# A change to a kernel

A Trainium2 kernel in raw Bass. Each change is traced through the code before it is run; then its result is given, and at the end why.

## The inputs

From the reference program:

~~~python
D_MODEL = 1024
BATCH = 1
SEQ = 512
DEPTH = 2
DEC_BATCH = 8
DEC_SEQ = 4
PAST_LEN = 4096
PAGE_SIZE = 128
D_FF = 2816
ML_HEADS = 4
ML_DK = 128
ML_DV = D_MODEL // ML_HEADS
GLA_HEADS = 4
GLA_DK = 128
GLA_DV = D_MODEL // GLA_HEADS
GLA_RANK = 16
GLA_TAU = 16.0
LRU_WIDTH = D_MODEL
LRU_BLOCKS = 8
LRU_BW = LRU_WIDTH // LRU_BLOCKS
LRU_C = 8.0
CONV_W = 4
CHUNK = 64
N_BRANCH = 3
EPS = 1e-6
ML_QK = ML_HEADS * ML_DK
GLA_QK = GLA_HEADS * GLA_DK
SPLITS = (ML_QK, ML_QK, D_MODEL, D_MODEL, 2 * ML_HEADS, GLA_QK, GLA_QK, D_MODEL, D_MODEL, GLA_RANK, LRU_WIDTH, LRU_WIDTH, N_BRANCH * D_MODEL)
D_IN = ML_QK * 2 + D_MODEL * 2 + 2 * ML_HEADS + GLA_QK * 2 + D_MODEL * 2 + GLA_RANK + LRU_WIDTH * 2 + N_BRANCH * D_MODEL
kernel_name = 'hybrid_mlstm_gla_rglru_macaron_step'
F32 = jnp.float32
~~~

The reference program's inputs, by name, type and shape:

~~~text
x_prompt: float32 [1, 512, 1024]
x_sample: float32 [8, 4, 1024]
state_mlstm_C: float32 [2, 8, 4, 256, 128]
state_mlstm_n: float32 [2, 8, 4, 128]
state_mlstm_m: float32 [2, 8, 4]
state_gla_S: float32 [2, 8, 4, 128, 256]
state_lru_h: float32 [2, 8, 1024]
state_lru_conv: float32 [2, 8, 3, 1024]
norm_ffn1: float32 [2, 1024]
w_ffn1_in: float32 [2, 1024, 5632]
w_ffn1_out: float32 [2, 2816, 1024]
norm_mix: float32 [2, 1024]
w_in: float32 [2, 1024, 11288]
b_ml_if: float32 [2, 8]
g_ml_norm: float32 [2, 1024]
w_gla_lr2: float32 [2, 16, 512]
b_gla_gate: float32 [2, 512]
g_gla_norm: float32 [2, 1024]
w_conv: float32 [2, 4, 1024]
b_conv: float32 [2, 1024]
w_lru_a: float32 [2, 8, 128, 128]
b_lru_a: float32 [2, 1024]
w_lru_i: float32 [2, 8, 128, 128]
b_lru_i: float32 [2, 1024]
lru_lambda: float32 [2, 1024]
w_out: float32 [2, 1024, 1024]
norm_ffn2: float32 [2, 1024]
w_ffn2_in: float32 [2, 1024, 5632]
w_ffn2_out: float32 [2, 2816, 1024]
norm_final: float32 [1024]
~~~

## The kernel

This version passes the check below. Parts that the changes do not touch are left out, as marked.

~~~python
from contextlib import ExitStack
import concourse.bass as bass
from concourse import mybir
F32 = mybir.dt.float32
F32R = mybir.dt.float32r
I32 = mybir.dt.int32
ALU = mybir.AluOpType
ACT = mybir.ActivationFunctionType
ds = bass.ds
P = 128
D = 1024
KT = D // P
DEPTH = 2
T = 512
SEQS, TS = 8, 4
NS = SEQS * TS
N = T + NS
HALF = N // 2
FF = 2816
HEADS = 4
DK = 128
DV = D // HEADS
C = 128
NC = T // C
EPS = 1e-6
NEG = -1e30
LEVELS = [64, 32, 16, 8, 4, 2, 1]
NL = len(LEVELS)
SM = DV + P
NLS = 2
FF_HALVES = [12, 10]
assert sum(FF_HALVES) * P == FF
W_SLOT = 2048
FFN_BLOCKS = sum(FF_HALVES) + 2 * KT
FFN_TILES = 2 * sum(FF_HALVES) + 2 * KT
HEAD_BLOCKS, HEAD_TILES = 4, 8
LRU_BLOCKS, LRU_TILES = 3, 6
MIX_BLOCKS = 2 * HEADS * HEAD_BLOCKS + KT // 2 * LRU_BLOCKS
GATE_TILES = 2
MIX_TILES = GATE_TILES + 2 * HEADS * HEAD_TILES + KT // 2 * LRU_TILES
OUT_BLOCKS, OUT_TILES = KT // 2, KT
BLK_MIX = FFN_BLOCKS
BLK_OUT = BLK_MIX + MIX_BLOCKS
BLK_FFN2 = BLK_OUT + OUT_BLOCKS
LAYER_BLOCKS = BLK_FFN2 + FFN_BLOCKS
TILE_MIX = FFN_TILES
TILE_OUT = TILE_MIX + MIX_TILES
TILE_FFN2 = TILE_OUT + OUT_TILES
LAYER_TILES = TILE_FFN2 + FFN_TILES
V_MIX, V_FFN2, V_NEXT, V_GML, V_GGLA = 0, 8, 16, 24, 32
V_CONV, V_BCONV, V_BA, V_BI, V_LAM, V_BGLA = 40, 72, 80, 88, 96, 104
V_COLS = 108
V_FIRST = DEPTH * V_COLS
V_ALL = V_FIRST + KT
GATE_W = KT * P
STORES = 2 + HEADS * 3 + HEADS * 2 + 4
def spread(ap, dim, n):
    shape = list(ap.shape)
    shape[dim] = n
    return ap.broadcast_to(shape)
class Chain:
    def __init__(self, eng, sem, ready):
        self.eng, self.sem, self.ready, self.n = eng, sem, ready, 0
        self.spare = eng.alloc_register(f"{sem.name}_spare")
        eng.reg_mov(self.spare, 1)
    def hold(self):
        self.eng.reg_alu(self.spare, self.spare, 1, ALU.max)
    def end(self):
        self.eng.wait_ge(self.ready, self.spare)
    def restart(self):
        self.hold()
        self.eng.sem_clear(self.sem)
        self.n = 0
    def link(self, ins):
        self.n += 1
        ins.then_inc(self.sem, 1)
        self.eng.wait_ge(self.sem, self.n)
CONST_LOADS = 21
def trunk(nc, x_T, w_up1, w_down1, w_mix, w_gates, w_o, w_up2, w_down2, vec, b_if, w_lr2, w_ra, w_ri, consts, level_masks,
          m0, c0, n0, s0, h0, conv0, o_y, o_pc, o_pm, o_ps, o_ph, o_pconv,
          o_sc, o_sn, o_sm, o_ss, o_sh, o_sconv, rows_dram):
    with ExitStack() as ctx:
        def sb(name, shape, dt=F32, where=ctx):
            return where.enter_context(nc.sbuf_tensor(name, shape, dt))
        def sem(name):
            return ctx.enter_context(nc.semaphore(name))
        x = sb("x", [P, KT, N])
        xh = sb("xh", [P, KT, N], F32R)
        xl = sb("xl", [P, KT, N], F32R)
        stage = sb("stage", [P, 2, W_SLOT])
        wh = sb("wh", [P, 2, W_SLOT], F32R)
        wl = sb("wl", [P, 2, W_SLOT], F32R)
        V = sb("vectors", [P, V_ALL])
        ones = sb("ones", [P, P])
        ident = sb("ident", [P, P])
        eps_t = sb("eps_t", [P, 1])
        one_t = sb("one_t", [P, 1])
        zero_t = sb("zero_t", [P, 1])
        acc = sb("acc", [P, N])
        sq = sb("sq", [P, N])
        xg = sb("xg", [P, N])
        sd = sb("sd", [P, N])
        rstd = sb("rstd", [P, N])
        sdT = sb("sdT", [P, 5])
        rstdT = sb("rstdT", [P, 5])
        c8 = sb("c8", [P, DEPTH * KT])
        nc8 = sb("nc8", [P, DEPTH * KT])
        masks = sb("masks", [P, NL, P], I32)
        neg_p = sb("neg_p", [P, P])
        neg_s = sb("neg_s", [NS, NS])
        seqm = sb("seqm", [P, SEQS])
        seq0 = sb("seq0", [P, SEQS])
        wSs = sb("wSs", [P, NS])
        pick = sb("pick", [P, 2, NS])
        reset = sb("reset", [P, N])
        bif = sb("bif", [HEADS, DEPTH, 2])
        m0t = sb("m0t", [HEADS, DEPTH, SEQS])
        t8 = sb("t8", [P, SEQS])
        m_out = sb("m_out", [HEADS, 1 + SEQS])
        ff = ExitStack()
        hh = sb("hh", [P, FF_HALVES[0], N], F32R, ff)
        hl = sb("hl", [P, FF_HALVES[0], N], F32R, ff)
        gwh, gwl = (t[:, FF_HALVES[1]:FF_HALVES[0], :].rearrange("p t n -> p (t n)")[:, 0:GATE_W] for t in (hh, hl))
# ... lines 124 to 130 left out
        heads = ExitStack()
        qT = sb("qT", [P, N], where=heads)
        kT = sb("kT", [P, N], where=heads)
        qs = sb("qs", [P, N], where=heads)
        val = sb("val", [P, NC + 1, DV + P], where=heads)
        seven = sb("seven", [P, NL, N], where=heads)
        wS = sb("wS", [P, N], where=heads)
        Kw = sb("Kw", [P, NC, P], where=heads)
        Kf = sb("Kf", [P, P], where=heads)
        w1 = sb("w1", [P, 1], where=heads)
        K4 = sb("K4", [P, P], F32R, heads)
# ... lines 142 to 144 left out
        CS = sb("CS", [P, SEQS, DV], where=heads)
# ... lines 146 to 173 left out
        def psum(name, shape):
            return ctx.enter_context(nc.psum_tensor(name, shape, F32))
        pair = [psum("stream_a", [P, 2, 512]), psum("stream_b", [P, 2, 512])]
        Q = psum("mix", [P, 4, 512])
        const_loaded = sem("const_loaded")
        x_loaded = [sem("x_loaded_0"), sem("x_loaded_1")]
        vec_loaded = sem("vec_loaded")
# ... lines 181 to 205 left out
        dve_chain, act_chain = sem("dve_chain"), sem("act_chain")
# ... lines 207 to 220 left out
        b_fac, b_ring, b_took = sem("b_factors"), sem("b_ring_full"), sem("b_ring_took")
# ... lines 222 to 232 left out
        glr = xg[64:80, :]
        kh, bc, eb = sq, acc, sd
        rr, aa = sd, (sq, xg)
        first_sq = (sq, xg)
        def halves(ap):
            return ap.rearrange("p (a b) -> p a b", a=2)
        def banks(p):
            return p[:, :, 0:HALF]
        block = ctx.enter_context(nc.Block())
        @block.sync
        def _(sp):
            sp.dma_start(V[:], vec).then_inc(vec_loaded, 16)
            sp.dma_start(x[:, KT // 2:KT, :], x_T[:, KT // 2:KT, :]).then_inc(x_loaded[1], 16)
            def load(n, slot, src):
                sp.wait_ge(split_done, n + 1)
                width = src.shape[1]
                sp.dma_start(stage[:, slot, 0:width], src).then_inc(block_loaded[slot], 16)
            def ffn(L, first, w_up, w_down, gates=False):
                n = L * LAYER_BLOCKS + first
# ... lines 252 to 281 left out
        def _(pool):
            pool.memset(eps_t[:], EPS)
            pool.memset(zero_t[:], 0.0)
            pool.memset(wSs[:], 0.0)
            pool.memset(seq0[:], 0.0)
            pool.memset(pick[:], 0.0)
            pool.memset(one_t[:], 1.0).then_inc(split_done, 2)
            pool.memset(rstdT[:], 1.0).then_inc(tile_done, 2)
            pool.memset(sdT[:], 1.0).then_inc(init_done, 1)
            pool.wait_ge(x_loaded[1], 16)
            col = 0
            for dst, rows, copies in ((ident, P, 1), (ones, P, 1), (neg_p, P, 1), (neg_s, NS, 1),
                                      (seqm, NS, P // NS), (reset, P, 1)):
                width = dst.shape[1]
                for g in range(copies):
                    pool.dma_start(dst[g * rows:(g + 1) * rows, :],
                                   consts[0:rows, col:col + width]).then_inc(const_loaded, 16)
                if dst is seqm:
                    pool.wait_ge(init_done, 1)
                    pool.dma_start(seq0[0:NS, :], consts[0:NS, col:col + width]).then_inc(const_loaded, 16)
                col += width
            for s_ in range(SEQS):
                g, h, tok = s_ % 4, s_ // 4, s_ * TS
                pool.dma_start(pick[g * NS:(g + 1) * NS, h, tok:tok + TS],
                               consts[0:NS, tok:tok + TS]).then_inc(const_loaded, 16)
            pool.dma_start(masks[:], level_masks).then_inc(const_loaded, 16)
            pool.dma_start(bif[:], b_if).then_inc(const_loaded, 16)
            pool.dma_start(m0t[:], m0).then_inc(const_loaded, 16)
        @block.tensor
        def _(pe):
            def three_pass(out, lhs, rhs, first, last):
                (lh, ll), (rh, rl) = lhs, rhs
                for a, b, f, z in ((lh, rh, first, False), (ll, rh, False, False), (lh, rl, False, last)):
                    mm = [pe.matmul(out(h), a(h), b(h), start=f, stop=z) for h in range(2)]
                return mm[-1]
            def block_ready(n):
                pe.wait_ge(split_done, n + 3)
            def tile(t, slot, k_tiles, width, col, act=(xh, xl), weights=(wh, wl), late=None, fresh=None,
                     count=1, ks=None):
                p = pair[slot]
                ks = ks or range(k_tiles)
# ... lines 323 to 336 left out
            def norm_squares():
                pe.wait_ge(const_loaded, 16 * CONST_LOADS)
                for h in range(2):
                    mm = pe.matmul(Q[:, h, 0:HALF], ones[:], acc[:, h * HALF:(h + 1) * HALF], start=True, stop=True)
                return mm
            def ffn_in_block(L, n, t, j, norm=None):
                block_ready(n)
                tile(t, 0, KT, 2 * P, 0, weights=(wh[:, j], wl[:, j]), fresh=norm)
                if norm is not None:
                    pe.wait_ge(acc_ready, norm)
                    norm_squares().then_inc(norm_sum, 1)
                tile(t + 1, 1, KT, 2 * P, P, weights=(wh[:, j], wl[:, j]))
            def ffn(L, first, first_tile, h_base, norm):
                n = L * LAYER_BLOCKS + first
                t = L * LAYER_TILES + first_tile
                hd = L * (2 * sum(FF_HALVES)) + h_base
                for half, tiles in enumerate(FF_HALVES):
                    start = 0
                    if half == 0:
                        for j in range(2):
                            ffn_in_block(L, n + j, t + 2 * j, j, norm if j == 0 else None)
                        start = 1
                    with pe.Fori(start, tiles // 2) as i:
# ... lines 360 to 368 left out
            def value_tiles(t, j):
                for which, starts in enumerate(([c * C for c in range(NC)], [N - C])):
                    pe.wait_ge(tile_free, t + which + 1)
                    for c, tok in enumerate(starts):
                        out = pair[which][:, c // 2, c % 2 * DV:(c % 2 + 1) * DV]
                        for k in range(KT):
                            for a, b, f, z in ((xh, wh, k == 0, False), (xl, wh, False, False),
                                               (xh, wl, False, k == KT - 1)):
                                mm = pe.matmul(out, a[:, k, tok:tok + C], b[:, j, k * DV:(k + 1) * DV],
                                               start=f, stop=z)
                    mm.then_inc(tile_done, 1)
            def pair_block(n, t, j, after_first=None, inside=((), ())):
                block_ready(n)
                for e in range(2):
                    done = 0
                    for k, between in inside[e]:
                        tile(t + e, e, KT, 2 * P, e * P, weights=(wh[:, j], wl[:, j]), ks=range(done, k))
                        between()
                        done = k
                    tile(t + e, e, KT, 2 * P, e * P, weights=(wh[:, j], wl[:, j]), ks=range(done, KT))
                    if after_first and e == 0:
                        after_first()
            def gate_block(L):
                pe.wait_ge(gate_split, L + 1)
                tile(L * LAYER_TILES + (TILE_MIX + 1), 1, KT, P, 0, weights=(gwh, gwl), count=GATE_TILES,
                     fresh=L * (3 * KT) + 2 * KT)
                pe.wait_ge(acc_ready, L * (3 * KT) + 2 * KT)
                norm_squares()
                for c in range(NC + 1):
                    tok = c * C if c < NC else N - C
                    mm = pe.matmul(Q[:, 2, c:c + 1], acc[:, tok:tok + C], ones[:, 0:1], start=True, stop=True)
                mm.then_inc(norm_sum, 1)
            def state_reads(b_, done):
                for s_ in range(SEQS):
                    g, h = s_ % 4, s_ // 4
                    mm = pe.matmul(Q[g * NS:(g + 1) * NS, b_, h * DV:(h + 1) * DV], qs[:, T:N], CS[:, s_, :],
                                   start=True, stop=True)
                mm.then_inc(done, 1)
            def sample_states(b_, v, out_col):
                for h in range(2):
                    c0_ = h * DV + v * P
                    mm = pe.matmul(Q[:, b_, out_col:out_col + NS], hsq[:, 0, c0_:c0_ + P], pick[:, h, :],
                                   start=False, stop=h == 1, skip_group_check=True)
                return mm
            def sample_updates(pair_, b_, done):
                for e in range(2):
                    mm = pe.matmul(Q[:, b_, e * DV:(e + 1) * DV], Kws[:, 2 * pair_ + e, :], V4[:],
                                   start=True, stop=True)
                mm.then_inc(done, 1)
            def column_sum(src, b_, done):
                for h in range(2):
                    mm = pe.matmul(Q[:, b_ + h, 0:HALF], ones[:], src[:, h * HALF:(h + 1) * HALF], start=True, stop=True)
                mm.then_inc(done, 1)
            def mlstm_head(L, i, first=False):
                B = L * HEADS + i
# ... lines 424 to 439 left out
                pe.transpose(Q[0:NS, 2, NS:NS + P], kT[:, sm], ident[:])
                mm = pe.matmul(Q[0:NS, 2, 0:NS], kT[:, sm], qT[:, sm], start=True, stop=True)
                if first:
                    pe.wait_ge(a_row, L + 1)
                    for c in range(NC + 1):
                        row = merged[0:HEADS, 3, :]
                        m = C if c < NC else NS
                        mm = pe.matmul(Q[0:m, 2, 200 + c * HEADS:200 + (c + 1) * HEADS], row[:, c * C:c * C + m],
                                       ident[0:HEADS, 0:HEADS], start=True, stop=True)
                mm.then_inc(a_scores, 1)
                def updates():
                    pe.wait_ge(a_kw, B + 1)
                    for c in range(NC):
                        pe.matmul(Q[:, c, 0:DV + P], Kw[:, c, :], val[:, c, :], start=True, stop=True).then_inc(a_u, 1)
                def sample_out(v):
                    pe.matmul(Q[:, 3, SM + v * NS:SM + (v + 1) * NS], val[:, NC, v * P:(v + 1) * P],
                              wSs[:], start=True, stop=False, skip_group_check=True)
                    if v < 2:
                        sample_states(3, v, SM + v * NS)
                def reads():
                    pe.wait_ge(a_cs, B * 32 + 32)
                    pe.wait_ge(a_c, B * NC + NC)
                    state_reads(3, a_rd)
                pair_block(n + 2, t + 4, 0, updates, ((), ((KT - 2, reads),)))
                def over_chunks(v):
                    vs = slice(v * P, (v + 1) * P)
                    for c in range(NC):
                        sl = slice(c * C, (c + 1) * C)
                        mm = pe.matmul(Q[:, v, sl], val[:, c, vs], wS[:, sl], start=True, stop=c == 0)
                        if c:
                            mm = pe.matmul(Q[:, v, sl], Cst[:, c - 1, vs], qs[:, sl], start=False, stop=True)
                    return mm
                over_chunks(2)
                pe.wait_ge(a_rows_read, B + 1)
# ... lines 474 to 476 left out
                pe.matmul(Q[:, 3, SM + 2 * NS:SM + 3 * NS], ones[:], qn[:], start=False, stop=True,
                          skip_group_check=True)
                pe.matmul(Q[:, 3, SM + 3 * NS:SM + 3 * NS + SEQS], Kf[:], seq0[:],
                          start=True, stop=True).then_inc(a_den, 1)
                over_chunks(0)
                over_chunks(1).then_inc(a_out, 1)
                def mean():
                    pe.wait_ge(a_h, B + 1)
                    column_sum(wS, 0, a_mean)
                    pe.wait_ge(a_keys, B + 1)
                    sample_updates(0, 2, a_us)
                    sample_updates(1, 3, a_us)
                def third():
                    pe.wait_ge(head_samples, taken + 1)
                    sample_updates(2, 2, a_us)
# ... lines 492 to 496 left out
            def decays(B, b_):
                pe.wait_ge(b_lr, B * 16 + 16)
                for h in range(2):
                    mm = pe.matmul(Q[:, b_ + h, 0:HALF], lr2[64:80, :], xg[64:80, h * HALF:(h + 1) * HALF],
                                   start=True, stop=True)
                mm.then_inc(b_z, 1)
            def gla_head(L, i, first=False, last=False):
                B = L * HEADS + i
                n = L * LAYER_BLOCKS + i * HEAD_BLOCKS + (BLK_MIX + HEADS * HEAD_BLOCKS)
                t = L * LAYER_TILES + i * HEAD_TILES + (TILE_MIX + GATE_TILES + HEADS * HEAD_TILES)
                if first:
                    pe.wait_ge(root_done, L * (2 * HEADS) + HEADS + 1 + i)
                    decays(B, 0)
                pair_block(n, t, 0)
                block_ready(n + 1)
                value_tiles(t + 2, 1)
                sm = slice(T, N)
                def ring(r):
                    if r >= 4:
                        pe.wait_ge(b_took, B * 10 + (r - 3))
                    return r % 4
                def scores():
                    pe.wait_ge(b_fac, B + 1)
                    pe.wait_ge(root_done, L * (2 * HEADS) + HEADS + 1 + i)
                    for r in range(NL + 1):
                        q = ring(r)
                        for c in range(NC):
                            sl = slice(c * C, (c + 1) * C)
                            lhs, rhs = (kT[:, sl], qT[:, sl]) if r == 0 else (seven[:, r - 1, sl], seven[:, r - 1, sl])
                            mm = pe.matmul(Q[:, q, sl], lhs, rhs, start=True, stop=True)
                        mm.then_inc(b_ring, 1)
                    q = ring(NL + 1)
                    for c in range(NC):
                        sl = slice(c * C, (c + 1) * C)
                        mm = pe.transpose(Q[:, q, sl], kh[:, sl], ident[:])
                    mm.then_inc(b_ring, 1)
                    q = ring(NL + 2)
                    pe.transpose(Q[0:NS, q, P:2 * P], kh[:, sm], ident[:])
                    pe.matmul(Q[0:NS, q, 0:NS], kT[:, sm], qT[:, sm], start=True, stop=True)
                    for e in range(NLS):
                        lv = seven[:, NL - NLS + e, sm]
                        mm = pe.matmul(Q[0:NS, q, (e + 1) * NS:(e + 2) * NS], lv, lv, start=True, stop=True)
                    mm.then_inc(b_ring, 1)
                pair_block(n + 2, t + 4, 0, scores)
                pe.wait_ge(b_took, B * 10 + 10)
                for c in range(NC):
                    pe.matmul(Q[:, c, 0:DV], Kw[:, c, :], val[:, c, 0:DV], start=True, stop=True).then_inc(b_u, 1)
                def chunk_outputs(v):
                    vs = slice(v * P, (v + 1) * P)
                    for c in range(NC):
                        sl = slice(c * C, (c + 1) * C)
                        mm = pe.matmul(Q[:, v, sl], val[:, c, vs], wS[:, sl], start=True, stop=c == 0)
                        if c:
                            mm = pe.matmul(Q[:, v, sl], Cst[:, c - 1, vs], qs[:, sl], start=False, stop=True)
                    return mm
                def outputs():
                    pe.wait_ge(b_c, B * NC + NC)
                    if not last:
                        decays(B + 1, 2)
                    chunk_outputs(0)
# ... lines 557 to 578 left out
            def lru_pair(L, i, j2):
# ... lines 580 to 582 left out
                def gates(j):
                    if j2 == 0 and j == 0:
                        pe.wait_ge(l_w, L * 64 + i * 32 + 32)
                    pe.wait_ge(l_xc, pr * 2 + (j + 1))
                    pe.wait_ge(l_sig, pr * 2 + (j + 1))
                    for w_, b_ in ((wra, 0), (wri, 2)):
                        for h in range(2):
                            mm = pe.matmul(Q[:, b_ + h, 0:HALF], w_[:, 2 * j2 + j, :], xc[:, j, h * HALF:(h + 1) * HALF],
                                           start=True, stop=True)
                    mm.then_inc(l_ri, 1)
                s0_ = j2 % 2
                pair_block(n, t, s0_)
                pair_block(n + 1, t + 2, 1 - s0_, lambda: gates(0))
                gates(1)
                pair_block(n + 2, t + 4, s0_)
            with pe.Fori(0, DEPTH) as L:
                ffn(L, 0, 0, 0, L * (3 * KT) + KT)
# ... lines 600 to 623 left out
        def _(act):
            chain = Chain(act, act_chain, init_done)
            act.dma_start(x[:, 0:KT // 2, :], x_T[:, 0:KT // 2, :]).then_inc(x_loaded[0], 16)
            act.wait_ge(init_done, 1)
            def ln_1p_exp_neg_abs(dst, src, done):
                chain.link(act.activation(dst, src, ACT.Abs))
                chain.link(act.activation(dst, dst, ACT.Exp, scale=-1.0))
                act.activation(dst, dst, ACT.Ln, bias=one_t[0:dst.shape[0], :]).then_inc(done, 1)
            def split_hi(nh, slot, through, width):
                act.wait_ge(block_loaded[slot], nh * 16 + 16)
                act.wait_ge(tile_done, through + 3)
                act.activation(wh[:, slot, 0:width], stage[:, slot, 0:width], ACT.Copy).then_inc(hi_done, 1)
            def high_part(m, g_col):
                act.activation(xh[:, m, :], x[:, m, :], ACT.Copy, scale=V[:, ds(g_col, 1)]).then_inc(xh_ready, 1)
# ... lines 638 to 648 left out
            def decay_rates():
                for l in range(DEPTH):
                    ln_1p_exp_neg_abs(c8[:, l * KT:(l + 1) * KT],
                                      V[:, l * V_COLS + V_LAM:l * V_COLS + V_LAM + KT], c8_in)
            def norm_root(k, tokens_too=False):
                act.wait_ge(norm_sum, k + 1)
                if tokens_too:
                    act.activation(sdT[:], Q[:, 2, 0:NC + 1], ACT.Sqrt, bias=eps_t[:], scale=1.0 / D)
                act.activation(halves(sd[:]), banks(Q[:, 0:2]), ACT.Sqrt, bias=eps_t[:],
                               scale=1.0 / D).then_inc(sd_ready, 1)
            def tile_taken(t):
                act.wait_ge(tile_free, t + 3)
            def squares(t, m, g_col):
                tile_taken(t)
                high_part(m, g_col)
                act.activation(sq[:], x[:, m, :], ACT.Square).then_inc(sq_ready, 1)
# ... lines 665 to 669 left out
                    def up(i, width):
                        for j in range(2):
                            tj = i * 4 + (t + 2 * j)
                            tile_taken(tj)
                            act.activation(sg[:], gs[:], ACT.Silu).then_inc(silu_done, 1)
                            split_hi(i + (nh + 1), j, tj + 1, width)
# ... lines 676 to 685 left out
                    def down(i, width):
                        for j in range(2):
                            if half == 1:
                                squares(i * 2 + (t + j), i * 2 + j, g_col + i * 2 + j)
                            if width:
                                split_hi(i + (nh + 1), j, i * 2 + (t + j), width)
# ... lines 692 to 695 left out
            def gate_tiles(t):
                for v in range(2):
                    if v:
                        yield
                    tile_taken(t + v)
                    act.activation(Gm[:, v, :], tg[:], ACT.Sigmoid).then_inc(gate_act, 1)
                for v in range(2):
                    yield
                    tile_taken(t + 2 + v)
                    act.activation(tg[:], tg[:], ACT.Sigmoid).then_inc(gate_act, 1)
            def head_root():
                act.activation(halves(hsq[:, 1, :]), banks(Q[:, 0:2]), ACT.Sqrt, bias=eps_t[:],
                               scale=1.0 / DV).then_inc(root_done, 1)
            def load_rows(i):
                act.dma_start(RB[:, 0:3, :].rearrange("p a b -> p (a b)"),
                              spread(rows_dram[ds(i, 1), 0:3 * N], 0, P)).then_inc(a_rows, 16)
            def mlstm_head(L, i, first=False, last=False):
                B = L * HEADS + i
# ... lines 714 to 754 left out
            def log_decays(L, i):
                B = L * HEADS + i
                act.wait_ge(b_zin, B + 1)
                if i + 1 < HEADS:
                    act.dma_start(lr2[64:80, :], w_lr2[L, i + 1]).then_inc(b_lr, 16)
                chain.restart()
                ln_1p_exp_neg_abs(seven[:, 1, :], seven[:, 0, :], b_ln)
            def gla_head(L, i):
                B = L * HEADS + i
# ... lines 764 to 775 left out
                act.activation(eb[:], bc[:], ACT.Exp, scale=inv)
                act.activation(kh[:], kh[:], ACT.Exp, scale=inv).then_inc(b_exp, 1)
                split_hi(nh + 1, 1, t + 3, 2 * D)
                gates = gate_tiles(t + 4)
# ... lines 780 to 816 left out
                def gelu(v):
                    tile_taken(t + 2 + v)
                    act.activation(lyg[:, v, :], lyg[:, v, :], ACT.Gelu_apprx_tanh).then_inc(l_act, 1)
                def split(b):
                    split_hi(nh + (3 * j2 + b) // 2, (3 * j2 + b) % 2, t + 2 * b - 3, 2 * D)
# ... lines 822 to 831 left out
            def mix(L):
# ... lines 833 to 859 left out
                for dst, src in ((o_ph[L], ph), (o_sh[L], sh), (o_pconv[L], pcv), (o_sconv[L], scv)):
                    act.dma_start(dst, src[:]).then_inc(state_stored, 16)
                with act.Fori(0, OUT_BLOCKS // 2) as i:
                    for j in range(2):
# ... lines 864 to 874 left out
        def _(dve):
# ... lines 876 to 879 left out
            def tile_ready(t):
                dve.wait_ge(tile_done, t + 3)
            def take(t, slot, dst, scale=None):
                tile_ready(t)
                if scale is None:
                    ins = tt_(halves(dst), banks(pair[slot]), rs2, ALU.mult)
                else:
                    ins = stt(halves(dst), banks(pair[slot]), scale, rs2, ALU.mult, ALU.mult)
                ins.then_inc(tile_free, 1)
                dve.wait_ge(tile_free, t + 3)
            def split_lo(n, slot, width):
                dve.wait_ge(hi_done, n + 1)
                tt_(wl[:, slot, 0:width], stage[:, slot, 0:width], wh[:, slot, 0:width].bitcast(F32),
                    ALU.subtract).then_inc(split_done, 1)
            def prepare(m, g_col, n_sq, squares=sq):
                dve.wait_ge(xh_ready, n_sq + 1)
                stt(xl[:, m, :], x[:, m, :], V[:, ds(g_col, 1)], xh[:, m, :].bitcast(F32), ALU.mult, ALU.subtract)
                dve.wait_ge(sq_ready, n_sq + 1)
                tt_(acc[:], acc[:], squares[:], ALU.add).then_inc(acc_ready, 1)
                dve.wait_ge(acc_ready, n_sq + 1)
            def residual(t, slot, m, scale):
                tile_ready(t)
                stt(halves(x[:, m, :]), banks(pair[slot]), scale, halves(x[:, m, :]),
                    ALU.mult, ALU.add).then_inc(tile_free, 1)
                dve.wait_ge(tile_free, t + 3)
            def clear_acc():
                chain.restart()
                link(dve.memset(acc[:], 0.0))
            def reciprocal_norm(k):
                dve.wait_ge(sd_ready, k + 1)
                chain.restart()
                link(dve.reciprocal(rstd[:], sd[:]))
# ... lines 912 to 941 left out
                    def down(i, width):
                        chain.restart()
                        for j in range(2):
                            residual(i * 2 + (t + j), j, i * 2 + j, 0.5)
                            if half == 1:
                                prepare(i * 2 + j, g_col + i * 2 + j, norm * KT + i * 2 + (KT + j))
                            if width:
                                split_lo(i * 2 + (n + 2 + j), j, width)
# ... lines 950 to 969 left out
            def decay_rates():
                dve.wait_ge(c8_in, DEPTH)
                for l in range(DEPTH):
                    s_ = slice(l * KT, (l + 1) * KT)
                    lam = V[:, l * V_COLS + V_LAM:l * V_COLS + V_LAM + KT]
                    link(ts_(t8[:, 0:KT], lam, -1.0, 0.0, ALU.mult, ALU.max))
                    link(tt_(t8[:, 0:KT], t8[:, 0:KT], c8[:, s_], ALU.add))
                    link(ts_(c8[:, s_], t8[:, 0:KT], -8.0, None, ALU.mult))
                    link(ts_(nc8[:, s_], t8[:, 0:KT], 8.0, None, ALU.mult))
            def gate_rows(L):
                R = [merged[0:HEADS, r, :] for r in range(KT)]
# ... lines 981 to 1012 left out
            def take_values(t):
                take_prompt_values(t)
                take_sample_values(t + 1)
            def take_prompt_values(t):
                tile_ready(t)
                tt_(val[:, 0:NC, 0:DV], pair[0][:].rearrange("p a (b v) -> p (a b) v", b=2),
                    spread(rstdT[:, 0:NC].unsqueeze(2), 2, DV), ALU.mult).then_inc(tile_free, 1)
                dve.wait_ge(tile_free, t + 3)
            def take_sample_values(t):
                tile_ready(t)
                v_ = val[0:NS, NC, 0:DV]
                ts_(v_, pair[1][C - NS:C, 0, 0:DV], rstdT[C - NS:C, NC:NC + 1], None, ALU.mult).then_inc(tile_free, 1)
                dve.wait_ge(tile_free, t + 3)
            def four_parts(dst, src, high, low):
                for g in high:
                    ins = dve.tensor_copy(dst[g * NS:(g + 1) * NS], src)
                link(ins)
                for g in low:
                    ins = tt_(dst[g * NS:(g + 1) * NS], src, dst[0:NS].bitcast(F32), ALU.subtract)
                link(ins)
            def masked_keys(src):
                four_parts(V4, val[0:NS, NC, 0:DV], (0, 1), (2, 3))
                four_parts(K4, src, (0, 2), (1, 3))
                return tt_(Kws[:], spread(K4[:].bitcast(F32).unsqueeze(1), 1, SEQS), spread(seqm[:].unsqueeze(2), 2, P),
                           ALU.mult)
            def take_gate(L, i, t, slot, v, acts, kind, g_col, between=None):
                take(t, slot, tg[:])
                if between:
                    between()
                dve.wait_ge(gate_act, acts + 1)
                if kind == "silu":
                    link(tt_(Gm[:, v, :], Gm[:, v, :], tg[:], ALU.mult))
                if kind == "branch":
                    link(stt(Gm[:, v, :], Gm[:, v, :], V[:, ds(g_col, 1)], tg[:], ALU.mult, ALU.mult))
            def states(c_, width, dec, b_of, up, done, base):
                dve.wait_ge(up, base + (c_ + 1))
                src = Q[:, b_of(c_), 0:width]
                if c_ == 0:
                    ins = dve.tensor_copy(Cst[:, 0, 0:width], src)
                else:
                    ins = stt(Cst[:, c_, 0:width], Cst[:, c_ - 1, 0:width], dec(c_), src, ALU.mult, ALU.add)
                ins.then_inc(done, 1)
                dve.wait_ge(done, base + (c_ + 1))
            def sample_states(decay, pair_, b_, updated, B, number):
                dve.wait_ge(updated, B * 4 + (pair_ + 1))
                for e in range(2):
                    s_ = 2 * pair_ + e
                    k = T + s_ * TS + TS - 1
                    ins = stt(CS[:, s_, :], CS[:, s_, :], decay[:, k:k + 1], Q[:, b_, e * DV:(e + 1) * DV],
                              ALU.mult, ALU.add)
                ins.then_inc(head_samples, 1)
                dve.wait_ge(head_samples, number * 4 + (pair_ + 2))
            def square_sum(squared, k, done):
                dve.wait_ge(squared, k + 1)
                tt_(hsq[:, 0, :], hsq[:, 0, :], hsq[:, 1, :], ALU.add).then_inc(done, 1)
                dve.wait_ge(done, k + 1)
# ... lines 1069 to 1082 left out
            def mlstm_head(L, i, first=False):
                B = L * HEADS + i
# ... lines 1085 to 1117 left out
                tt_(Kw[:], Q[:, 1, :].rearrange("p (c t) -> p c t", c=NC),
                    spread(exv[:, :, C - 1:C], 2, P), ALU.mult).then_inc(a_kw, 1)
                dve.wait_ge(a_kw, B + 1)
                masked_keys(Kf[0:NS]).then_inc(a_keys, 1)
                dve.wait_ge(a_keys, B + 1)
                dve.wait_ge(a_cs, B * 32 + 32)
# ... lines 1124 to 1142 left out
                dve.wait_ge(a_out, B + 1)
                link(tt_(Hh[:, :, 0:T], Q[:, 0:2, :], spread(tg[:, 0:T].unsqueeze(1), 1, 2), ALU.mult))
                tt_(wS[:], Hh[:, 0, :], Hh[:, 1, :], ALU.add).then_inc(a_h, 1)
                take_gate(L, i, t + 6, 0, 0, acts + 2, "branch", gcol)
                dve.wait_ge(a_mean, B + 1)
# ... lines 1148 to 1158 left out
            def take_decays(L, i, b_):
                z = seven[:, 0, :]
                dve.wait_ge(b_z, L * HEADS + i + 1)
                ts_(halves(z), banks(Q[:, b_:b_ + 2]), V[:, ds(L * V_COLS + i + V_BGLA, 1)], None, ALU.add).then_inc(b_zin, 1)
            def sum_decays(L, i):
                z, l_, la = seven[:, 0, :], seven[:, 1, :], seven[:, 2, :]
                dve.wait_ge(b_ln, L * HEADS + i + 1)
                link(stt(la, z, 0.0, l_, ALU.min, ALU.subtract))
                link(dve.tensor_tensor_scan(bc[:], reset[:], la, 0.0, ALU.mult, ALU.add))
            def gla_head(L, i, first=False, last=False):
                B = L * HEADS + i
# ... lines 1170 to 1173 left out
                gcol = L * V_COLS + i * 2 + V_GGLA
                chain.restart()
                if first:
                    take_decays(L, i, 0)
                take(t, 0, qT[:], DK ** -0.5)
                if first:
                    sum_decays(L, i)
                for l in range(NL):
                    h_ = LEVELS[l]
                    m_ = N if l >= NL - NLS else T
                    bv = bc[:, 0:m_].rearrange("p (n a h) -> p n a h", a=2, h=h_)
                    ev = seven[:, l, 0:m_].rearrange("p (n a h) -> p n a h", a=2, h=h_)
                    mid = spread(bv[:, :, 0, h_ - 1:h_], 2, h_)
                    tt_(ev[:, :, 1, :], bv[:, :, 1, :], mid, ALU.subtract)
                    ins = tt_(ev[:, :, 0, :], mid, bv[:, :, 0, :], ALU.subtract)
                link(ins)
                bp = bc[:, 0:T].rearrange("p (c t) -> p c t", c=NC)
                bs = bc[:, T:N].rearrange("p (c t) -> p c t", c=SEQS)
                tt_(kh[:, 0:T].rearrange("p (c t) -> p c t", c=NC), spread(bp[:, :, C - 1:C], 2, C), bp, ALU.subtract)
                tt_(kh[:, T:N].rearrange("p (c t) -> p c t", c=SEQS), spread(bs[:, :, TS - 1:TS], 2, TS), bs,
                    ALU.subtract).then_inc(b_diff, 1)
                take(t + 1, 1, kT[:])
                split_lo(n + 2, 0, 2 * D)
                dve.wait_ge(b_exp, B + 1)
                for l in range(NL):
                    if l == NL // 2:
                        take_prompt_values(t + 2)
                    h_ = LEVELS[l]
                    m_ = N if l >= NL - NLS else T
                    ev = seven[:, l, 0:m_].rearrange("p (n a h) -> p n a h", a=2, h=h_)
                    for a, src in ((1, qT), (0, kT)):
                        sv = src[:, 0:m_].rearrange("p (n a h) -> p n a h", a=2, h=h_)
                        tt_(ev[:, :, a, :], ev[:, :, a, :], sv[:, :, a, :], ALU.mult)
                tt_(qs[:], qT[:], eb[:], ALU.mult)
                link(tt_(kh[:], kh[:], kT[:], ALU.mult))
                take_sample_values(t + 3)
                dve.memset(t8[:], 0.0).then_inc(b_fac, 1)
                split_lo(n + 3, 1, 2 * D)
                take_gate(L, i, t + 4, 0, 0, acts, "silu", None)
                def ring(r):
                    dve.wait_ge(b_ring, B * 10 + (r + 1))
                def level(r):
                    ring(r)
                    av = wS[:, 0:T].rearrange("p (c t) -> p c t", c=NC)
                    src = Q[:, r % 4, :].rearrange("p (c t) -> p c t", c=NC)
                    if r == 0:
                        ins = tt_(av, src, spread(ident[:].unsqueeze(1), 1, NC), ALU.mult)
                    else:
                        chain.hold()
                        ins = dve.copy_predicated(av, spread(masks[:, r - 1, :].unsqueeze(1), 1, NC), src)
                    ins.then_inc(b_took, 1)
                    dve.wait_ge(b_took, B * 10 + (r + 1))
                for r in range(NL + 1):
                    level(r)
                ring(8)
                dve.tensor_copy(Kw[:], Q[:, 0, :].rearrange("p (c t) -> p c t", c=NC)).then_inc(b_took, 1)
                ring(9)
                As = wSs[0:NS]
                link(tt_(As, Q[0:NS, 1, 0:NS], ident[0:NS, 0:NS], ALU.mult))
                for e in range(NLS):
                    link(dve.copy_predicated(As, masks[0:NS, NL - NLS + e, 0:NS], Q[0:NS, 1, (e + 1) * NS:(e + 2) * NS]))
                dve.tensor_copy(Kf[0:NS], Q[0:NS, 1, P:2 * P]).then_inc(b_took, 1)
                dve.wait_ge(b_took, B * 10 + 10)
                take_gate(L, i, t + 5, 1, 1, acts + 1, "silu", None)
                split_lo(n + 4, 0, 2 * D)
                for c in range(NC):
                    states(c, DV, lambda c_: eb[:, c_ * C + C - 1:(c_ + 1) * C], lambda c_: c_, b_u, b_c, B * NC)
                if not last:
                    take_decays(L, i + 1, 2)
                masked_keys(Kf[0:NS]).then_inc(b_keys, 1)
                dve.wait_ge(b_keys, B + 1)
                merge_head(HEADS - 1 if first else i - 1, first, number - 1)
                take_gate(L, i, t + 6, 0, 0, acts + 2, "branch", gcol)
                dve.wait_ge(b_out, B + 1)
                dve.tensor_copy(Hh[:, :, 0:T], Q[:, 0:2, :])
                dve.wait_ge(b_outs, B + 1)
                dve.tensor_copy(Hh[:, :, T:N], Q[:, 2, 0:2 * NS].rearrange("p (v t) -> p v t", v=2)).then_inc(b_h, 1)
                sample_states(eb, 0, 3, b_us, B, number)
                square_sum(b_sq, B, b_sqs)
                def between():
                    sample_states(eb, 1, 2, b_us, B, number)
                    sample_states(eb, 2, 3, b_us, B, number)
                    if not last:
                        sum_decays(L, i + 1)
# ... lines 1258 to 1261 left out
            def lru_pair(L, i, j2, before):
                pr = L * (KT // 2) + i * 2 + j2
                n = L * LAYER_BLOCKS + i * (2 * LRU_BLOCKS) + (BLK_MIX + 2 * HEADS * HEAD_BLOCKS + LRU_BLOCKS * j2)
                t = L * LAYER_TILES + i * 12 + (TILE_MIX + GATE_TILES + 2 * HEADS * HEAD_TILES + 6 * j2)
                chain.restart()
                def at(j):
                    return i * 4 + (2 * j2 + j)
                def take_x(j):
                    tile_ready(t + j)
                    tt_(lxp[:, j, 3:3 + HALF], pair[j][:, 0, 0:HALF], rstd[:, 0:HALF], ALU.mult)
                    tt_(lxp[:, j, 3 + HALF:3 + T], pair[j][:, 1, 0:T - HALF], rstd[:, HALF:T], ALU.mult)
                    tt_(lxs[:, j, :, 3:3 + TS],
                        pair[j][:, 1, T - HALF:HALF].rearrange("p (s t) -> p s t", t=TS),
                        rstd[:, T:N].rearrange("p (s t) -> p s t", t=TS), ALU.mult).then_inc(tile_free, 1)
                    dve.wait_ge(tile_free, t + (j + 3))
                    dve.wait_ge(l_vec, L * 32 + 32)
                    link(dve.tensor_copy(lxs[:, j, :, 0:3], cv0[:, at(j), :, :]))
# ... lines 1279 to 1293 left out
                def recur(j):
# ... lines 1295 to 1301 left out
                    link(tt_(ii[:, j], ii[:, j], tt[:, j], ALU.mult))
                    starts = slice(T, N, TS)
                    link(tt_(t8[:], aa[j][:, starts], h0t[:, at(j), :], ALU.mult))
                    link(tt_(ii[:, j, starts], ii[:, j, starts], t8[:], ALU.add))
# ... lines 1306 to 1309 left out
                def take_y(v):
                    take(t + 2 + v, v, lyg[:, v, :])
                def split(b):
                    split_lo(n + b, (3 * j2 + b) % 2, 2 * D)
# ... lines 1314 to 1330 left out
                def merge(v):
                    dve.wait_ge(l_act, pr * 4 + (3 + v))
                    link(tt_(tt[:, v], tt[:, v], lyg[:, v, :], ALU.mult))
                    link(tt_(tt[:, v], tt[:, v], hseq[:, v, :], ALU.mult))
                    link(tt_(tt[:, v], tt[:, v], merged[:, at(v), :], ALU.add))
                    link(dve.tensor_copy(mh[:, at(v), :], tt[:, v]))
                    tt_(ml[:, at(v), :], tt[:, v], mh[:, at(v), :].bitcast(F32), ALU.subtract).then_inc(m_ready, 1)
                    dve.wait_ge(m_ready, pr * 2 + (v + 1))
# ... lines 1339 to 1398 left out
    def up(w):
        w = w.reshape(DEPTH, KT, P, 2, FF // P, P)
        return w.transpose(0, 4, 2, 1, 3, 5).reshape(DEPTH, FF // P, P, 2 * D)
    def down(w):
        w = w.reshape(DEPTH, FF // P, P, KT, P).transpose(0, 3, 2, 1, 4)
        b = np.zeros((DEPTH, 2 * KT, P, FF_HALVES[0] * P), f)
        first = 0
        for h, n in enumerate(FF_HALVES):
            b[:, h * KT:(h + 1) * KT, :, 0:n * P] = w[:, :, :, first:first + n].reshape(DEPTH, KT, P, n * P)
            first += n
        return b
    def blocks(w):
        n = w.shape[2] // (2 * P)
        return w.reshape(DEPTH, KT, P, n, 2 * P).transpose(0, 3, 2, 1, 4).reshape(DEPTH, n, P, 2 * D)
# ... lines 1413 to 1430 left out
    def feat(v):
        return v.reshape(DEPTH, -1, P).transpose(0, 2, 1)
# ... lines 1433 to 1462 left out
_OUTS = {
# ... lines 1464 to 1468 left out
def kernel(**inputs):
# ... lines 1470 to 1475 left out
    for name, v in _layout(inputs).items():
        arrays[f"in_{name}"] = v
        args[name] = nc.dram_tensor(f"in_{name}", v.shape, mb.dt.from_np(v.dtype), kind="ExternalInput").ap()
    for name, shape in _OUTS.items():
        args[name] = nc.dram_tensor(f"out_{name}", shape, mb.dt.float32, kind="ExternalOutput").ap()
    args["rows_dram"] = nc.dram_tensor("rows_scratch", (HEADS, 4 * N), mb.dt.float32, kind="Internal").ap()
# ... lines 1482 to 1497 left out
~~~

## The check

Each version is built for the chip and then run in the instruction-level simulator with its race detector on. The run must end, and the outputs must be finite and agree with the reference within bounds. A version can fail by a data race, a semaphore race, a deadlock, NaN or inf, wrong values, a read of memory that it has not written, or a refusal by the build. The simulator fills memory that was never written with NaN and refuses most reads of bytes that still belong to an earlier tile.

## Change 1, to the kernel above

~~~diff
--- before.py
+++ after.py
@@ -28,6 +28,8 @@
 NL = len(LEVELS)
 SM = DV + P
 NLS = 2
+G = 32
+NIN = sum(h < G for h in LEVELS)
 FF_HALVES = [12, 10]
 assert sum(FF_HALVES) * P == FF
 W_SLOT = 2048
@@ -75,7 +77,7 @@
         self.n += 1
         ins.then_inc(self.sem, 1)
         self.eng.wait_ge(self.sem, self.n)
-CONST_LOADS = 21
+CONST_LOADS = 20 + 2 * (P // G)
 def trunk(nc, x_T, w_up1, w_down1, w_mix, w_gates, w_o, w_up2, w_down2, vec, b_if, w_lr2, w_ra, w_ri, consts, level_masks,
           m0, c0, n0, s0, h0, conv0, o_y, o_pc, o_pm, o_ps, o_ph, o_pconv,
           o_sc, o_sn, o_sm, o_ss, o_sh, o_sconv, rows_dram):
@@ -105,7 +107,9 @@
         rstdT = sb("rstdT", [P, 5])
         c8 = sb("c8", [P, DEPTH * KT])
         nc8 = sb("nc8", [P, DEPTH * KT])
-        masks = sb("masks", [P, NL, P], I32)
+        masks = sb("masks", [P, NIN, G], I32)
+        ident_g = sb("ident_g", [P, G])
+        inner = sb("inner", [P, NC, G])
         neg_p = sb("neg_p", [P, P])
         neg_s = sb("neg_s", [NS, NS])
         seqm = sb("seqm", [P, SEQS])
@@ -304,7 +308,10 @@
                 g, h, tok = s_ % 4, s_ // 4, s_ * TS
                 pool.dma_start(pick[g * NS:(g + 1) * NS, h, tok:tok + TS],
                                consts[0:NS, tok:tok + TS]).then_inc(const_loaded, 16)
-            pool.dma_start(masks[:], level_masks).then_inc(const_loaded, 16)
+            for g in range(P // G):
+                rows = slice(g * G, (g + 1) * G)
+                pool.dma_start(masks[rows], level_masks[rows, NL - NIN:NL, rows]).then_inc(const_loaded, 16)
+                pool.dma_start(ident_g[rows], consts[rows, rows]).then_inc(const_loaded, 16)
             pool.dma_start(bif[:], b_if).then_inc(const_loaded, 16)
             pool.dma_start(m0t[:], m0).then_inc(const_loaded, 16)
         @block.tensor
@@ -511,34 +518,38 @@
                 block_ready(n + 1)
                 value_tiles(t + 2, 1)
                 sm = slice(T, N)
-                def ring(r):
-                    if r >= 4:
-                        pe.wait_ge(b_took, B * 10 + (r - 3))
-                    return r % 4
                 def scores():
                     pe.wait_ge(b_fac, B + 1)
                     pe.wait_ge(root_done, L * (2 * HEADS) + HEADS + 1 + i)
-                    for r in range(NL + 1):
-                        q = ring(r)
+                    for c in range(NC):
+                        for l, groups in ((0, (0, 1)), (1, (0, 2))):
+                            for g in groups:
+                                k0, q0 = c * C + g * G, c * C + (g // (2 - l) * (2 - l) + 2 - l if l else 2) * G
+                                q1 = q0 + LEVELS[l]
+                                mm = pe.matmul(Q[g * G:(g + 1) * G, 0, q0:q1], seven[:, l, k0:k0 + G],
+                                               seven[:, l, q0:q1], start=True, stop=True)
+                    mm.then_inc(b_ring, 1)
+                    for r in range(NIN + 1):
+                        lhs, rhs = (kT, qT) if r == 0 else (seven[:, NL - NIN + r - 1, :],) * 2
                         for c in range(NC):
-                            sl = slice(c * C, (c + 1) * C)
-                            lhs, rhs = (kT[:, sl], qT[:, sl]) if r == 0 else (seven[:, r - 1, sl], seven[:, r - 1, sl])
-                            mm = pe.matmul(Q[:, q, sl], lhs, rhs, start=True, stop=True)
-                        mm.then_inc(b_ring, 1)
-                    q = ring(NL + 1)
+                            for g in range(P // G):
+                                k0, o = c * C + g * G, r % 4 * P + c * G
+                                mm = pe.matmul(Q[g * G:(g + 1) * G, 1 + r // 4, o:o + G], lhs[:, k0:k0 + G],
+                                               rhs[:, k0:k0 + G], start=True, stop=True)
+                        if r in (3, NIN):
+                            mm.then_inc(b_ring, 1)
                     for c in range(NC):
                         sl = slice(c * C, (c + 1) * C)
-                        mm = pe.transpose(Q[:, q, sl], kh[:, sl], ident[:])
+                        mm = pe.transpose(Q[:, 3, sl], kh[:, sl], ident[:])
                     mm.then_inc(b_ring, 1)
-                    q = ring(NL + 2)
-                    pe.transpose(Q[0:NS, q, P:2 * P], kh[:, sm], ident[:])
-                    pe.matmul(Q[0:NS, q, 0:NS], kT[:, sm], qT[:, sm], start=True, stop=True)
+                    pe.transpose(Q[0:NS, 2, 2 * P:3 * P], kh[:, sm], ident[:])
+                    pe.matmul(Q[0:NS, 2, 3 * P:3 * P + NS], kT[:, sm], qT[:, sm], start=True, stop=True)
                     for e in range(NLS):
                         lv = seven[:, NL - NLS + e, sm]
-                        mm = pe.matmul(Q[0:NS, q, (e + 1) * NS:(e + 2) * NS], lv, lv, start=True, stop=True)
+                        mm = pe.matmul(Q[0:NS, 2, 3 * P + (e + 1) * NS:3 * P + (e + 2) * NS], lv, lv, start=True, stop=True)
                     mm.then_inc(b_ring, 1)
                 pair_block(n + 2, t + 4, 0, scores)
-                pe.wait_ge(b_took, B * 10 + 10)
+                pe.wait_ge(b_took, B + 1)
                 for c in range(NC):
                     pe.matmul(Q[:, c, 0:DV], Kw[:, c, :], val[:, c, 0:DV], start=True, stop=True).then_inc(b_u, 1)
                 def chunk_outputs(v):
@@ -1211,29 +1222,39 @@
                 split_lo(n + 3, 1, 2 * D)
                 take_gate(L, i, t + 4, 0, 0, acts, "silu", None)
                 def ring(r):
-                    dve.wait_ge(b_ring, B * 10 + (r + 1))
-                def level(r):
-                    ring(r)
-                    av = wS[:, 0:T].rearrange("p (c t) -> p c t", c=NC)
-                    src = Q[:, r % 4, :].rearrange("p (c t) -> p c t", c=NC)
-                    if r == 0:
-                        ins = tt_(av, src, spread(ident[:].unsqueeze(1), 1, NC), ALU.mult)
-                    else:
-                        chain.hold()
-                        ins = dve.copy_predicated(av, spread(masks[:, r - 1, :].unsqueeze(1), 1, NC), src)
-                    ins.then_inc(b_took, 1)
-                    dve.wait_ge(b_took, B * 10 + (r + 1))
-                for r in range(NL + 1):
-                    level(r)
-                ring(8)
-                dve.tensor_copy(Kw[:], Q[:, 0, :].rearrange("p (c t) -> p c t", c=NC)).then_inc(b_took, 1)
-                ring(9)
+                    dve.wait_ge(b_ring, B * 5 + (r + 1))
+                def chunks(ap):
+                    return ap.rearrange("p (c t) -> p c t", c=NC)
+                def compact(r):
+                    return chunks(Q[:, 1 + r // 4, r % 4 * P:(r % 4 + 1) * P])
+                av = chunks(wS[:, 0:T])
+                if first:
+                    link(dve.memset(wS[:, 0:T], 0.0))
+                ring(0)
+                src = chunks(Q[:, 0, :])
+                for rows, cols_ in ((slice(0, 2 * G), slice(2 * G, P)), (slice(0, G), slice(G, 2 * G)),
+                                    (slice(2 * G, 3 * G), slice(3 * G, P))):
+                    dve.tensor_copy(av[rows, :, cols_], src[rows, :, cols_])
+                ring(1)
+                link(tt_(inner[:], compact(0), spread(ident_g[:].unsqueeze(1), 1, NC), ALU.mult))
+                for r in range(1, NIN + 1):
+                    if r == 4:
+                        ring(2)
+                    link(dve.copy_predicated(inner[:], spread(masks[:, r - 1, :].unsqueeze(1), 1, NC), compact(r)))
+                for g in range(P // G):
+                    rows = slice(g * G, (g + 1) * G)
+                    dve.tensor_copy(av[rows, :, rows], inner[rows])
+                ring(3)
+                dve.tensor_copy(Kw[:], chunks(Q[:, 3, :]))
+                ring(4)
                 As = wSs[0:NS]
-                link(tt_(As, Q[0:NS, 1, 0:NS], ident[0:NS, 0:NS], ALU.mult))
+                s0_ = 3 * P
+                link(tt_(As, Q[0:NS, 2, s0_:s0_ + NS], ident[0:NS, 0:NS], ALU.mult))
                 for e in range(NLS):
-                    link(dve.copy_predicated(As, masks[0:NS, NL - NLS + e, 0:NS], Q[0:NS, 1, (e + 1) * NS:(e + 2) * NS]))
-                dve.tensor_copy(Kf[0:NS], Q[0:NS, 1, P:2 * P]).then_inc(b_took, 1)
-                dve.wait_ge(b_took, B * 10 + 10)
+                    link(dve.copy_predicated(As, masks[0:NS, NIN - NLS + e, 0:NS],
+                                             Q[0:NS, 2, s0_ + (e + 1) * NS:s0_ + (e + 2) * NS]))
+                dve.tensor_copy(Kf[0:NS], Q[0:NS, 2, 2 * P:3 * P]).then_inc(b_took, 1)
+                dve.wait_ge(b_took, B + 1)
                 take_gate(L, i, t + 5, 1, 1, acts + 1, "silu", None)
                 split_lo(n + 4, 0, 2 * D)
                 for c in range(NC):
~~~

### Trace

1. The hunks, in order.
- Constants: `G = 32`; `NIN` counts levels below 32 (16, 8, 4, 2, 1), so 5.
- `CONST_LOADS` becomes 20 + 2·4 = 28 (`const_loaded`).
- SBUF: `masks` shrinks to [128, 5, 32]; new `ident_g` [128, 32], `inner` [128, 4, 32].
- Pool: one `masks` DMA becomes four `masks` and four `ident_g` DMAs.
- TensorE `scores`: ring and its `b_took` waits removed; fixed banks 0 to 3 of `Q`; five `b_ring` increments; `b_took` wait becomes `B + 1`.
- VectorE `gla_head`: `ring` waits `B*5 + r + 1`; memset of `wS` on the first head; block copies, `inner` chain, `Kw`, `As`, `Kf` read from new places; one `b_took` increment.

2. Load count. Before: ident, ones, neg_p, neg_s (4), seqm (4), seq0 (1), reset (1), pick (8), masks, bif, m0t (3) = 21, matching the old constant. After: 21 − 1 + 8 = 28, so `norm_squares` waits for 448, the full total. `consts[rows, rows]` lies in columns 0:128, the identity, so `ident_g[p, j]` is 1 at j = p mod 32. `masks[rows]` takes levels 2:7, shape [32, 5, 32] on both sides. SBUF use falls: 3584 B becomes 640 + 128 + 512 B per partition.

3. Off-diagonal indices. The expression for `q0` parses as `(A if l else 2) * G`.
- l = 0, g = 0 and 1: q0 = c·128 + 64, q1 = q0 + 64; keys at c·128 + 0 and + 32.
- l = 1, g = 0: A = 0 // 1 · 1 + 2 − 1 = 1, columns 32:64 of the chunk.
- l = 1, g = 2: A = 2 + 1 = 3, columns 96:128, keys 64:96.
In `seven`, `a = 0` halves are multiplied by `kT` and `a = 1` halves by `qT`. Level 64: keys 0:64, queries 64:128. Level 32: keys 0:32 and 64:96, queries 32:64 and 96:128. The operands agree. For c = 3 the last write is partitions 64:96, columns 480:512, inside bank 0. The three copies read (0:64, 64:128), (0:32, 32:64), (64:96, 96:128) per chunk: exactly the written bytes.

4. Do the many `start=True` matmuls in one bank spoil each other? The Trainium skill, page "PSUM — Partial Sum Buffer", states that a first matmul clears the written-bits over bank and quadrant but leaves the data. Each new matmul is `start=True, stop=True`, so none accumulates and earlier columns keep their values. Outputs start at partitions 0, 32, 64, 96 with 32 columns of weights and full 128-row contraction: column tiles, the form `state_reads` also has with `Q[g * NS:(g + 1) * NS, ...]`, and legal start partitions.

5. Compact layout. r = 0..3 go to bank 1 at columns r·128 + c·32; r = 4, 5 go to bank 2 at columns 0:128 and 128:256. `compact(r)` reads the same bank and window, reshaped [128, 4, 32]. Level for r ≥ 1 is `NL - NIN + r - 1` = 2..6, and `masks[:, r - 1, :]` holds level 2 + r − 1. Sample mask index `NIN - NLS + e` = 3, 4 is levels 5, 6; rows 0:32 hold the same block as before. Shapes and levels match.

6. Semaphore counts. `b_ring` per head: bank 0 (1), r = 3 (2), r = 5 (3), bank 3 transposes (4), sample products (5). For B = 0 the waits are 1..5, for B = 3 they are 16..20, for B = 7 36..40. One engine increments, and its matmuls complete in program order per the Trainium skill, page "TensorE: Matmul & The Clock Gate". `b_took` gets one increment per head, on the `Kf` copy, waited for as `B + 1` by both engines. No wait can starve.

7. Bank 2 has two groups of TensorE writes in one head's `scores`. Can the second group overlap VectorE's reads of the first? For B = 0:
- TensorE raises `b_ring` to 3 with the last r = 5 matmul, runs four transposes into bank 3 (`b_ring` 4), then issues `pe.transpose(Q[0:NS, 2, 2 * P:3 * P], kh[:, sm], ident[:])` and three matmuls into `Q[0:NS, 2, 384:480]`, raising `b_ring` to 5.
- VectorE at `if r == 4: ring(2)` waits only for `b_ring >= 3`, then runs `copy_predicated(inner[:], ..., compact(4))` and `compact(5)`, reading bank 2, columns 0:256, all 128 partitions, quadrant 0 included.
- `ring(4)`, the wait for 5, comes only after those reads. On the TensorE side `scores` now holds no wait after `b_fac` and `root_done`; the `b_took` wait stands after `pair_block` returns, and the `pe.wait_ge(b_took, B * 10 + (r - 3))` inside the old ring is gone.
So nothing puts the sample writes before the reads, and nothing puts them after. Columns are disjoint (0:256 against 256:480), but the PSUM page warns that two engines on one bank and quadrant collide even at different addresses, and that guards must go by bank. Both sides touch bank 2, partitions 0:32. This is an unordered TensorE write against a VectorE read, present in every GLA head.

8. Other banks. Bank 0 is fully written before `b_ring` 1, bank 1 before 2, bank 3 before 4, and none is written again until `pe.wait_ge(b_took, B + 1)`. Those reads have writers ordered ahead of them. Earlier reads of `Q` against the start of `scores` are covered by `b_fac` and `root_done`, which now must cover all four banks, as they did for old rounds 0..3 that had no ring wait; the previous head's tail lines are left out.

9. `wS`. The memset is linked before the copies. Blocks below the diagonal are written only by that memset, under `if first`; whether later heads overwrite `wS` between uses depends on lines of `gla_head` that are left out. The off-diagonal and diagonal copies write disjoint bytes. `inner` writes are each linked before the next read; the four final copies read `inner` after the last link. Those copies carry no increment of their own, but the linked `As` instructions and the `b_took` increment follow on the same in-order queue, and TensorE reads `wS` in `chunk_outputs` after `b_took` and `b_c`. The next head's write to `inner` comes after `dve.wait_ge(b_took, B + 1)`.

10. Operands. `inner`, `ident_g`, `masks` start at partition 0 with one PSUM tensor input each; block copies start at 0, 32, 64 or 96 on both sides, with the 64-partition copy starting at 0. No operand breaks an engine rule.

11. Weighing. Counts, indices and operands close, so the build should accept the kernel and no hang is expected. The missing order in step 7 exists on every schedule and is met in the first GLA head of layer 0, before any question about stale `wS` blocks in later heads could show in outputs. The forecast is a PSUM bank conflict on bank 2 between the sample writes and the `compact(4)`, `compact(5)` reads; the doubt is whether the detector tracks by bank or only by bytes.

Verdict before the run: it fails with a data race (chance of passing: 17 in 100).

### Result

The version failed with a data race.

~~~text
PsumBankConflict: PSUM bank conflict (core 0): DVE READ(mix) and the earlier PE WRITE(mix) both use PSUM bank 6, partitions 0-31, and nothing orders them: the earlier instruction is PE instruction #5501 and engine DVE is only synchronized with PE instructions through #5496.
Prior Instruction I-3238 :  PE Matmult out=[dt.float32@mix_set+1280:[[2048, 32], [1, 128]]] in=[dt.float32@ident_set:[[128, 128], [1, 128]], dt.float32@sq_set+512:[[544, 128], [1, 32]]] start_tensor_calc=True stop_tensor_calc=True is_transpose=True tile_size=(128, 32) tile_position=(0, 0) 
Current Instruction I-9905 : DVE CopyPredicated wait:S[b_ring_full]>=3 out=[dt.float32@inner_set:[[128, 128], [1, 128]]] in=[dt.int32@masks_set+96:[[160, 128], [0, 4], [1, 32]], dt.float32@mix_set+1024:[[2048, 128], [1, 128]]]  update:S[dve_chain]++1
~~~

## Trying a fix

Step 7 found this. Bank 6 is bank 2 of `mix`: PE #5501 is the sample transpose at +1280, DVE I-9905 is `compact(4)` at +1024, and `b_ring_full` >= 3 covers PE only through #5496. `ring(2)` is too weak; the read must follow every bank 2 write.

~~~diff
--- before.py
+++ after.py
@@ -1240,5 +1240,5 @@
                 for r in range(1, NIN + 1):
                     if r == 4:
-                        ring(2)
+                        ring(4)
                     link(dve.copy_predicated(inner[:], spread(masks[:, r - 1, :].unsqueeze(1), 1, NC), compact(r)))
                 for g in range(P // G):
~~~

Waiting for `B * 5 + 5` puts both sample products and compact scores of bank 2 before the first VectorE read there. TensorE waits for nothing inside `scores` after `b_fac` and `root_done`, so the fifth increment arrives without `b_took` and no deadlock follows. The later waits for 4 and 5 already hold. The remaining risk is a hidden fault: stale `wS` blocks below the diagonal in later heads, or an order resting on left-out lines. Chance of passing: 88 in 100.

The patched version passed the check.

The pass confirms that waiting for the fifth count removes the conflict without deadlock; nothing ran on a chip. "The read must follow every bank 2 write" is too strong: the sample writes could instead wait for the reads. The patch cures the fault, but gives up overlap of the `compact(4)` and `compact(5)` reads with the bank 3 transposes. Another mend would be to move the sample writes ahead of the r = 5 matmul that raises `b_ring` to 3; `ring(2)` would then cover them. Moving them ahead of the transposes but after that increment would leave the conflict.

## Why change 1 failed

The rule comes from the Trainium skill, page "PSUM — Partial Sum Buffer": two engines must be kept apart by bank and quadrant, not by address. In the earlier kernel the sample writes followed `ring(NL + 2)`, whose `b_took` wait (`B * 10 + 6`) covered the last read of the bank they then used, bank 1 (round 5). By that page a chip is harmed whenever the two overlap: a collision error and wrong read data.

The trace in hindsight. Step 7 decided it, and it holds. Step 11's doubt is settled: for two engines in PSUM the detector tracks by bank and partitions, not bytes. Steps 8 and 9 rested on left-out lines of `gla_head`, and step 9 also on VectorE queue order for the copies into `wS` that carry no increment. The trace named no second fault. Its doubt about stale `wS` blocks in later heads concerns the `if first` memset, which the patched version leaves as it is; that version passed in the simulator.

To carry over. When a change packs several TensorE results into one PSUM bank and signals them separately, check that the reader's first wait on that bank and quadrant covers the last write there, or that later writes wait for the read. Disjoint columns do not separate two engines.
